# A change to a kernel

A Trainium2 kernel in raw Bass for eight cores. Each change is traced through the code before it is run; then its result is given, and at the end why.

## The reference

~~~python
import jax, jax.numpy as jnp
from jax import lax
import numpy as np
D_MODEL = 1024
BATCH = 4
SEQ = 4096
DEPTH = 1
CONV_DIM = D_MODEL
CONV_GROUPS = 8
CONV_K = 3
MLSTM_HEADS = 4
MLSTM_DQK = 128
MLSTM_DV = 256
MLSTM_DIM = MLSTM_HEADS * MLSTM_DV
CHUNK = 128
D_FF = 2816
N_MOD = 6
EPS = 1e-6
IN_SIZES = (CONV_DIM, CONV_DIM, CONV_DIM,
            MLSTM_HEADS * MLSTM_DQK, MLSTM_HEADS * MLSTM_DQK,
            MLSTM_DIM, MLSTM_DIM, MLSTM_HEADS, MLSTM_HEADS,
            D_MODEL, D_MODEL)
N_IN = 3 * CONV_DIM + 2 * MLSTM_HEADS * MLSTM_DQK + 2 * MLSTM_DIM + 2 * MLSTM_HEADS + 2 * D_MODEL
F_GATE_OFFSET = 3 * CONV_DIM + 2 * MLSTM_HEADS * MLSTM_DQK + 2 * MLSTM_DIM + MLSTM_HEADS
kernel_name = "hybrid_conv_mlstm_adaln_block"
def _split_points():
    pts, acc = [], 0
    for s in IN_SIZES[:-1]:
        acc += s
        pts.append(acc)
    return tuple(pts)
def rmsnorm(x, g):
    xf = x.astype(jnp.float32)
    y = xf * lax.rsqrt(jnp.mean(xf * xf, axis=-1, keepdims=True) + EPS)
    return (y * g.astype(jnp.float32)).astype(x.dtype)
def causal_dwconv(u, w):
    K = w.shape[0]
    S = u.shape[1]
    up = jnp.pad(u, ((0, 0), (K - 1, 0), (0, 0)))
    y = up[:, 0:S] * w[0]
    for j in range(1, K):
        y = y + up[:, j:j + S] * w[j]
    return y
def mlstm_chunkwise(q, k, v, i_raw, f_raw):
    B, H, S, DK = q.shape
    DV = v.shape[-1]
    L = CHUNK
    NC = S // L
    f32 = jnp.float32
    q = q.astype(f32).reshape(B, H, NC, L, DK) * (DK ** -0.5)
    k = k.astype(f32).reshape(B, H, NC, L, DK)
    v = v.astype(f32).reshape(B, H, NC, L, DV)
    log_i = i_raw.astype(f32).reshape(B, H, NC, L)
    log_f = jax.nn.log_sigmoid(f_raw.astype(f32)).reshape(B, H, NC, L)
    b = jnp.cumsum(log_f, axis=-1)
    g = b[..., -1]
    a = g[..., None] - b + log_i
    m_loc = jnp.max(a, axis=-1)
    w_loc = jnp.exp(a - m_loc[..., None])
    C_loc = jnp.einsum('bhcsk,bhcsv->bhckv', w_loc[..., None] * k, v)
    n_loc = jnp.einsum('bhcs,bhcsk->bhck', w_loc, k)
    def step(carry, xs):
        C, n, m = carry
        g_c, m_c, C_c, n_c = xs
        m_new = jnp.maximum(g_c + m, m_c)
        s_old = jnp.exp(g_c + m - m_new)
        s_new = jnp.exp(m_c - m_new)
        C_next = s_old[..., None, None] * C + s_new[..., None, None] * C_c
        n_next = s_old[..., None] * n + s_new[..., None] * n_c
        return (C_next, n_next, m_new), (C, n, m)
    init = (jnp.zeros((B, H, DK, DV), f32), jnp.zeros((B, H, DK), f32), jnp.zeros((B, H), f32))
    xs = (jnp.moveaxis(g, 2, 0), jnp.moveaxis(m_loc, 2, 0),
          jnp.moveaxis(C_loc, 2, 0), jnp.moveaxis(n_loc, 2, 0))
    _, (C_prev, n_prev, m_prev) = lax.scan(step, init, xs)
    C_prev = jnp.moveaxis(C_prev, 0, 2)
    n_prev = jnp.moveaxis(n_prev, 0, 2)
    m_prev = jnp.moveaxis(m_prev, 0, 2)
    tri = jnp.tril(jnp.ones((L, L), dtype=bool))
    Dlog = b[..., :, None] - b[..., None, :] + log_i[..., None, :]
    Dlog = jnp.where(tri, Dlog, -jnp.inf)
    inter = b + m_prev[..., None]
    m_t = jnp.maximum(inter, jnp.max(Dlog, axis=-1))
    wts = jnp.exp(Dlog - m_t[..., None]) * jnp.einsum('bhctk,bhcsk->bhcts', q, k)
    s_inter = jnp.exp(inter - m_t)
    num = jnp.einsum('bhcts,bhcsv->bhctv', wts, v) \
        + s_inter[..., None] * jnp.einsum('bhctk,bhckv->bhctv', q, C_prev)
    den = jnp.sum(wts, axis=-1) + s_inter * jnp.einsum('bhctk,bhck->bhct', q, n_prev)
    h = num / jnp.maximum(jnp.abs(den), jnp.exp(-m_t))[..., None]
    return h.reshape(B, H, S, DV)
def mixer(h, w_in, b_in, conv_mix_w, mlstm_head_g, w_proj_conv, w_proj_mlstm, w_out):
    B, S, _ = h.shape
    proj = h @ w_in + b_in
    xin, bg, cg, q, k, v, o, ig, fg, gate_c, gate_m = jnp.split(proj, _split_points(), axis=-1)
    y_conv = bg * causal_dwconv(cg * xin, conv_mix_w)
    p_conv = y_conv @ w_proj_conv
    H = MLSTM_HEADS
    to_heads = lambda t, d: t.reshape(B, S, H, d).transpose(0, 2, 1, 3)
    hm = mlstm_chunkwise(to_heads(q, MLSTM_DQK), to_heads(k, MLSTM_DQK), to_heads(v, MLSTM_DV),
                         ig.transpose(0, 2, 1), fg.transpose(0, 2, 1))
    hm = hm.transpose(0, 2, 1, 3).astype(h.dtype)
    hm = rmsnorm(hm, mlstm_head_g)
    hm = jax.nn.sigmoid(o).reshape(B, S, H, MLSTM_DV) * hm
    p_mlstm = hm.reshape(B, S, MLSTM_DIM) @ w_proj_mlstm
    z = jax.nn.sigmoid(gate_c) * p_conv + jax.nn.sigmoid(gate_m) * p_mlstm
    return z @ w_out
def conv_ffn(h, w_up, conv_ffn_w, w_down):
    up = h @ w_up
    a, gt = jnp.split(up, 2, axis=-1)
    a = causal_dwconv(a, conv_ffn_w)
    return (jax.nn.silu(a) * gt) @ w_down
def setup_inputs(seed: int = 0) -> dict:
    key = jax.random.key(seed)
    ks = jax.random.split(key, 20)
    f32 = jnp.float32
    nrm = lambda k, shape, scale: jax.random.normal(k, shape, f32) * scale
    b_in = nrm(ks[6], (DEPTH, N_IN), 0.01)
    f_bias = jnp.linspace(3.0, 6.0, MLSTM_HEADS, dtype=f32)
    b_in = b_in.at[:, F_GATE_OFFSET:F_GATE_OFFSET + MLSTM_HEADS].add(f_bias)
    return {
        "x": nrm(ks[0], (BATCH, SEQ, D_MODEL), 1.0),
        "c": nrm(ks[1], (BATCH, D_MODEL), 1.0),
        "w_ada": nrm(ks[2], (DEPTH, D_MODEL, N_MOD * D_MODEL), 0.5 * D_MODEL ** -0.5),
        "b_ada": nrm(ks[3], (DEPTH, N_MOD * D_MODEL), 0.01),
        "g_norm_mix": 1.0 + nrm(ks[4], (DEPTH, D_MODEL), 0.05),
        "w_in": nrm(ks[5], (DEPTH, D_MODEL, N_IN), D_MODEL ** -0.5),
        "b_in": b_in,
        "conv_mix_w": nrm(ks[7], (DEPTH, CONV_K, CONV_DIM), CONV_K ** -0.5),
        "mlstm_head_g": 1.0 + nrm(ks[8], (DEPTH, MLSTM_HEADS, MLSTM_DV), 0.05),
        "w_proj_conv": nrm(ks[9], (DEPTH, CONV_DIM, D_MODEL), CONV_DIM ** -0.5),
        "w_proj_mlstm": nrm(ks[10], (DEPTH, MLSTM_DIM, D_MODEL), MLSTM_DIM ** -0.5),
        "w_out": nrm(ks[11], (DEPTH, D_MODEL, D_MODEL), D_MODEL ** -0.5),
        "g_norm_ffn": 1.0 + nrm(ks[12], (DEPTH, D_MODEL), 0.05),
        "w_up": nrm(ks[13], (DEPTH, D_MODEL, 2 * D_FF), D_MODEL ** -0.5),
        "conv_ffn_w": nrm(ks[14], (DEPTH, CONV_K, D_FF), CONV_K ** -0.5),
        "w_down": nrm(ks[15], (DEPTH, D_FF, D_MODEL), D_FF ** -0.5),
        "g_final": 1.0 + nrm(ks[16], (D_MODEL,), 0.05),
    }
def reference(x, c, w_ada, b_ada, g_norm_mix, w_in, b_in, conv_mix_w, mlstm_head_g,
              w_proj_conv, w_proj_mlstm, w_out, g_norm_ffn, w_up, conv_ffn_w, w_down, g_final):
    for l in range(DEPTH):
        mod = jax.nn.silu(c) @ w_ada[l] + b_ada[l]
        sh1, sc1, gt1, sh2, sc2, gt2 = jnp.split(mod[:, None, :], N_MOD, axis=-1)
        h = rmsnorm(x, g_norm_mix[l]) * (1.0 + sc1) + sh1
        x = x + gt1 * mixer(h, w_in[l], b_in[l], conv_mix_w[l], mlstm_head_g[l],
                            w_proj_conv[l], w_proj_mlstm[l], w_out[l])
        h = rmsnorm(x, g_norm_ffn[l]) * (1.0 + sc2) + sh2
        x = x + gt2 * conv_ffn(h, w_up[l], conv_ffn_w[l], w_down[l])
    return rmsnorm(x, g_final)
~~~

## The kernel

This version passes the check below. Parts that the changes do not touch are left out, as marked.

~~~python
import itertools
import numpy as np
import concourse.bass as bass
import concourse.mybir as mybir
from concourse.bass_utils import run_bass_kernel_spmd
from contextlib import ExitStack
F32 = mybir.dt.float32
BF16 = mybir.dt.bfloat16
AF = mybir.ActivationFunctionType
ALU = mybir.AluOpType
AX = mybir.AxisListType
D = 1024
NIN = 8200
DFF = 2816
EPS = 1e-6
O_XIN, O_BG, O_CG, O_Q, O_K, O_V, O_O, O_IG, O_FG, O_GC, O_GM = 0, 1024, 2048, 3072, 3584, 4096, 5120, 6144, 6148, 6152, 7176
NSLOT = 6
NFF = 22
HAL = 4
NPF = 16
PLAST = 124
C0 = 16
NTP = C0 + 1024
PC_B, PC_ADA, PC_GMIX, PC_GFFN, PC_CW, PC_CWF, PC_GH, PC_BG, PC_FLAG, PC_C = 0, 56, 104, 112, 120, 144, 210, 218, 226, 227
NPC = 235
# ... lines 26 to 31 left out
def RL(name, n):
    return [Res(f"{name}{i}") for i in range(n)]
class Sched:
    def __init__(self, nc, es):
        self.nc = nc
        self.engs = {"pe": nc.tensor, "act": nc.scalar, "dve": nc.vector, "pool": nc.gpsimd, "sp": nc.sync}
        self.sem = {k: es.enter_context(nc.semaphore("s_" + k)) for k in self.engs}
# ... lines 39 to 46 left out
        for q in self.dq:
            for i, s in enumerate(self.dq[q]["sems"]):
                self.semobj[(q, i)] = s
    def _deps(self, e, reads, writes, own=False):
# ... lines 51 to 68 left out
    def _wait(self, e, deps):
        eng = self.engs[e]
        seen = self.seen[e]
        for k, v in deps.items():
            if seen.get(k, 0) >= v:
                continue
            eng.wait_ge(self.semobj[k], v)
            seen[k] = v
# ... lines 77 to 84 left out
    def op(self, e, fn, reads=(), writes=(), inc=True, own=False):
        self._wait(e, self._deps(e, reads, writes, own))
        ins = fn(self.engs[e])
        if inc:
            ins.then_inc(self.sem[e], 1)
            self.cnt[e] += 1
            self.pending[e] = False
            ev = (e, self.cnt[e])
        else:
            self.pending[e] = True
            ev = (e, self.cnt[e] + 1)
        self._mark(ev, reads, writes)
        return ins
    def dma(self, q, out, in_, reads=(), writes=(), **kw):
        dq = self.dq[q]
        i = dq["next"]
        dq["next"] = (i + 1) % len(dq["sems"])
        deps = self._deps(q, reads, writes)
        if dq["vals"][i] > 0:
            k = (q, i)
            if deps.get(k, 0) < dq["vals"][i]:
                deps[k] = dq["vals"][i]
        self._wait(q, deps)
        ins = self.engs[q].dma_start(out=out, in_=in_, **kw)
        ins.then_inc(dq["sems"][i], 16)
        dq["vals"][i] += 16
        self._mark(((q, i), dq["vals"][i]), reads, writes)
        return ins
    def reuse(self, news, olds):
        for n in news:
            for o in olds:
                if o.w is not None:
                    k, v = o.w
                    if n.r.get(k, 0) < v:
                        n.r[k] = v
                for k, v in o.r.items():
                    if n.r.get(k, 0) < v:
                        n.r[k] = v
    def barrier(self, engines=("pe", "act", "dve"), queues=("sp",)):
# ... lines 124 to 128 left out
        for e in engines:
            self._wait(e, {k: v for k, v in deps.items() if k != e or e in ("act", "dve")})
# ... lines 131 to 134 left out
def _build(plan, rec):
    nc = bass.Bass("TRN2", target_bir_lowering=False)
    dram = lambda name, shape, kind="ExternalInput": nc.dram_tensor(name, list(shape), F32, kind=kind).ap()
    x_d = dram("xin", [4096, D])
# ... lines 139 to 142 left out
    wg_d = dram("w_gate", [128, 64])
# ... lines 144 to 152 left out
    with ExitStack() as es:
        S = Sched(nc, es)
# ... lines 155 to 161 left out
        pcol = sb("pcol_t", [128, NPC])
        modc = sb("modc", [128, 48])
        G1 = sb("G1", [128, 8])
        G2 = sb("G2", [128, 8])
# ... lines 166 to 168 left out
        wgate = sb("wgate", [128, 8, 8], BF16)
        gt1bc = sb("gt1bc", [128, D], BF16)
        gt2bc = sb("gt2bc", [128, D], BF16)
# ... lines 172 to 178 left out
        wslot = [sb(f"wslot{i}", [128, 8, 512], BF16) for i in range(NSLOT)]
        xt = [sb(f"xt{i}", [128, D]) for i in range(2)]
        xnb = [sb(f"xnb{i}", [128, D], BF16) for i in range(4)]
# ... lines 182 to 188 left out
        psum = es.enter_context(nc.psum_tensor("psum", [128, 8, 512], F32))
# ... lines 190 to 197 left out
        def at(region, o, shape, dt=F32):
            n = 1
            for s_ in shape[1:]:
                n *= s_
            b0 = off[region] + o
            if dt == BF16:
                assert b0 % 4 == 0 and (n * 2) % 4 == 0, (region, o, shape)
                v = flat[0:shape[0], b0 // 4:b0 // 4 + n // 2].bitcast(BF16)
            else:
                v = flat[0:shape[0], b0 // 4:b0 // 4 + n]
            if len(shape) == 3:
                v = v.rearrange("p (a b) -> p a b", b=shape[2])
            elif len(shape) == 4:
                v = v.rearrange("p (a b c) -> p a b c", b=shape[2], c=shape[3])
            return v
        hT = at("A", 0, [128, 8, NTP], BF16)
        sgoT = at("B", 0, [128, 8, NTP], BF16)
        qT = at("C", 0, [128, 4, NTP], BF16)
        kT = at("C", 8320, [128, 4, NTP], BF16)
        zT = at("C", 0, [128, 8, NTP], BF16)
        ktok = at("D", 0, [128, 9, 512], BF16)
# ... lines 219 to 224 stand in the diff
        sgf_t = [at("F", 0, [128, NTP]), at("F", 8336, [128, NTP])]
        Sm = [at("F", 12512 + i * 1024, [128, 4, 128], BF16) for i in range(2)]
        Xs = [at("F", 14560, [128, 4, 257])]
        sg_t = [at("F", i * 2080, [128, NTP], BF16) for i in range(2)]
# ... lines 229 to 234 left out
        xnp = ([at("D", i * 2048, [128, D], BF16) for i in range(13)] + [at("E", i * 2048, [128, D], BF16) for i in range(3)])
        kwp = at("B", 0, [128, 16, 512], BF16)
        hTp = [at("F", i * 8192, [128, 8, 512], BF16) for i in range(2)]
        MT = at("F", 0, [128, 8, 512], BF16)
        nsb = at("F", 16384, [128, 512])
# ... lines 240 to 246 stand in the diff
        r_gt1, r_gt2, r_gfin, r_bv, r_bk, r_sqj, r_mc, r_uh, r_ah, r_y = (
            Res(n) for n in ("gt1", "gt2", "gfin", "bv", "bk", "sqj", "mc", "uh", "ah", "y"))
        r_C32, r_Cb = RL("C32_", 4), RL("Cb_", 4)
        r_stat = RL("stat", 64)
        r_ada1 = Res("ada1")
        state = {"bank": 0, "xt": 0, "xnb": 0, "stat": 0, "slot": 0, "resv": set()}
        def next_bank():
            b = state["bank"]
            while b in state["resv"]:
                b = (b + 1) % 8
            state["bank"] = (b + 1) % 8
            return b
# ... lines 259 to 263 left out
        def stat_col():
            c = state["stat"]
            state["stat"] = (c + 1) % 64
            return stat[:, c:c + 1], r_stat[c]
        def spec_src(spec):
# ... lines 269 to 275 stand in the diff
            _, _, kc, ncol = spec
# ... lines 277 to 283 stand in the diff
                W["issue"] += 1
        def load_w(name, t, kc=8, ncol=512):
            spec = (name, t, kc, ncol)
            if plan is None:
                rec.append(spec)
                i = state["slot"]
                state["slot"] = (i + 1) % NSLOT
                issue_w(i, spec)
                return i
            pump_w()
            k = W["use"]
            assert plan[k] == spec, (k, plan[k], spec)
            assert k in W["slot_of"], f"weight tile {k} {spec} has no slot"
            W["use"] += 1
            return W["slot_of"][k]
        def free_w(*slots):
            if plan is None:
                return
# ... lines 302 to 313 stand in the diff
                                               fill=0.0, base=0, channel_multiplier=1), reads=[r_const], writes=[r_const])
        S.op("pool", lambda e: e.memset(maskf[:], 1.0), writes=[r_const])
        S.op("pool", lambda e: e.affine_select(out=maskf[:], in_=maskf[:], pattern=[[1, 128]], compare_op=ALU.is_ge,
                                               fill=0.0, base=0, channel_multiplier=-1), reads=[r_const], writes=[r_const])
# ... lines 318 to 346 left out
        def ada_bcast(n, dst, r_dst, half):
            si = load_w("ada", n * T)
            row0 = half * 512 + (0 if n < 6 else 1024)
# ... lines 350 to 360 left out
        SH1, SH2 = 0, 24
# ... lines 362 to 371 left out
        def norm_to(src, r_src, dst, r_dst, p=128):
            rs, r_rs = rms_rstd(src, r_src, p)
            S.op("dve", lambda e: e.tensor_scalar(out=dst, in0=src, scalar1=rs, scalar2=None, op0=ALU.mult),
                 reads=list(r_src) + [r_rs], writes=[r_dst])
        def load_x(row0, p=128, after=()):
            i = state["xt"]
            state["xt"] = 1 - i
            S.dma("sp", xt[i][0:p, :], x_d[row0:row0 + p, :], reads=after, writes=[r_xt[i]])
            return i
        def xproc(row0, p=128, after=()):
            i = load_x(row0, p, after)
            j = state["xnb"]
# ... lines 384 to 390 stand in the diff
                c = 0
                for a, r_a, p in tiles:
                    S.op("pe", lambda e: e.matmul(psum[:, b, c:c + p], lhsT=a[0:p, k * 128:(k + 1) * 128], rhs=identb[0:p, 0:p], start=True, stop=True),
                         reads=[r_a, r_const], writes=[r_bank[b]], inc=(c + p == n))
                    c += p
                if k % 2 == 0:
                    S.op("act", lambda e: e.activation(out=dst[:, k, col0:col0 + n], in_=psum[:, b, 0:n], func=AF.Identity,
                                                       bias=modc[:, sh0 + k:sh0 + k + 1], scale=G[:, k:k + 1]),
                         reads=[r_bank[b], r_G, r_mod], writes=[r_dst[k]])
                else:
# ... lines 401 to 406 stand in the diff
        def proj_blocks(si, wcol0, src, reads_of, tbs, evac, ncol=512, after=None):
            wv = slot_view(si, 8, ncol)
            for (t0, n) in tbs:
                b = next_bank()
# ... lines 411 to 517 left out
        def gate_mm(src, r_src, c, cols, p, b):
            for k in range(8):
                S.op("pe", lambda e: e.matmul(psum[0:p, b, c * 8:c * 8 + 8], lhsT=src[:, k, cols:cols + p], rhs=wgate[:, k, :],
                                              start=(k == 0), stop=(k == 7)),
                     reads=[r_src[k], r_wgate], writes=[r_bank[b]], inc=(k == 7))
        def gate_evac(raw, r_raw, b, c0, c1, p):
            S.op("dve", lambda e: e.tensor_tensor(out=raw[0:p, c0:c1, :], in0=psum[0:p, b, c0 * 8:c1 * 8].rearrange("p (c g) -> p c g", g=8),
                                                  in1=pcol[0:p, PC_BG:PC_BG + 8].rearrange("p (o g) -> p o g", o=1).to_broadcast([p, c1 - c0, 8]),
# ... lines 526 to 545 stand in the diff
        state["resv"] = {GBK}
        si_k = load_w("in", IN_K)
        def tgroup(g):
            transp([(xnp[c], r_xnp[c], PLAST if c == NPF - 1 else 128) for c in range(g * 4, g * 4 + 4)], hTp[g % 2], 0, r_hTp[g % 2], G1, r_G1, SH1)
        def kproj(c):
# ... lines 551 to 553 left out
            b = next_bank()
            for k in range(8):
                S.op("pe", lambda e: e.matmul(psum[0:p, b, :], lhsT=src[:, k, o:o + p], rhs=wslot[si_k][:, k, :], start=(k == 0), stop=(k == 7)),
                     reads=[r_src[k], r_wslot[si_k]], writes=[r_bank[b]], inc=(k == 7))
# ... lines 558 to 571 stand in the diff
        def stage_layout(first):
# ... lines 573 to 597 stand in the diff
            for g, cs in enumerate(groups):
                for c in cs:
                    gate_mm(hT, r_h[g], c, chunks[c][0], chunks[c][1], b)
            c0 = 0
# ... lines 602 to 605 left out
        def run_stage(st, r_h, hooks):
            chunks, tbs, groups = LAY[st]
            nch = len(chunks)
            first = st == 0
            gof = {c: g for g, cs in enumerate(groups) for c in cs}
            NT = tbs[-1][0] + tbs[-1][1]
            T0 = tbs[0][0]
            def rd_h(k, t0, n):
                return [r_h[g][k] for g in sorted({gof[c] for c in hit(chunks, t0, n)})]
            def tbi(t0, n):
                return [i for i, (a, m) in enumerate(tbs) if a < t0 + n and t0 < a + m]
            r_q = [[Res(f"q{h}_{i}") for i in range(len(tbs))] for h in range(4)]
            r_k = [[Res(f"k{h}_{i}") for i in range(len(tbs))] for h in range(4)]
            r_ktok, r_v = RL("ktok", nch), RL("vaug", nch)
# ... lines 620 to 627 left out
            def evk(h):
                def f(b, t0, n):
                    S.op("act", lambda e: e.activation(out=kT[:, h, t0:t0 + n], in_=psum[:, b, 0:n], func=AF.Identity,
                                                       bias=pcol[:, PC_B + 28 + h:PC_B + 29 + h]),
                         reads=[r_bank[b], r_pc], writes=[r_k[h][tbi(t0, n)[0]]])
                return f
            def vproj(c, si_v):
                t0, p, _ = chunks[c]
# ... lines 636 to 672 left out
            def at_A(c):
                j = c % 2
                t0, p, _ = chunks[c]
# ... lines 676 to 683 left out
            def at_old(c):
# ... lines 685 to 688 left out
            def at_X(c):
                j = c % 2
                t0, p, _ = chunks[c]
# ... lines 692 to 698 left out
            def at_new(c):
# ... lines 700 to 707 left out
            def at_den(c):
                j = c % 2
                p = chunks[c][1]
                S.op("dve", lambda e: e.scalar_tensor_tensor(out=d4[j][0:p].rearrange("p (h o) -> p h o", o=1), in0=Xs[0][0:p, :, 256:257], scalar=-1.0,
                                                             in1=Xs[0][0:p, :, 256:257], op0=ALU.mult, op1=ALU.max),
                     reads=[r_Xs[0]], writes=[r_d4[j]])
# ... lines 714 to 736 stand in the diff
                j = c % 4
                t0, p, _ = chunks[c]
                for half in range(2):
                    b = next_bank()
# ... lines 741 to 751 left out
            def unit_o(j):
# ... lines 753 to 755 left out
                def ev(b, t0, n):
                    S.op("act", lambda e: e.activation(out=sgf_t[j % 2][:, t0:t0 + n], in_=psum[:, b, 0:n], func=AF.Sigmoid,
                                                       bias=pcol[:, PC_B + 48 + j:PC_B + 49 + j]), reads=[r_bank[b], r_pc], writes=[r_sgf[j % 2]])
# ... lines 759 to 764 left out
            r_yc = RL("yc", 8)
            S.reuse([r_xs, r_u, r_t3], hooks["F"] + r_sgf)
            S.reuse(r_yc, hooks["E"])
            def unit_x(j):
# ... lines 769 to 775 left out
                def after():
# ... lines 777 to 779 left out
            def unit_c(j):
# ... lines 781 to 784 left out
                         reads=[r_bank[b], r_pc, r_xs], writes=[r_u])
                def after():
                    if first:
                        S.op("dve", lambda e: e.tensor_scalar(out=u_t[:, 2 + T0:2 + T0 + HAL], in0=u_t[:, 2 + T0:2 + T0 + HAL],
# ... lines 789 to 795 stand in the diff
                                                                     in1=t3_t[:, T0:NT], op0=ALU.mult, op1=ALU.add), reads=[r_u, r_pc, r_t3], writes=[r_t3])
                    if j % 4 == 3:
                        free_w(cur[("c", j // 4)])
                yield from proj_blocks(cur[("c", j // 4)], (j % 4) * 128, hT, rd_h, tbs, ev, after=after)
            def unit_b(j):
# ... lines 801 to 804 left out
                def after():
# ... lines 806 to 820 left out
            S.reuse([r_bada], hooks["F"])
            units = [unit_x(0), unit_c(0)]
            for j in range(1, 8):
                units += [unit_x(j), unit_b(j - 1)] + ([unit_ada(j + 3)] if first else []) + [unit_c(j)]
# ... lines 825 to 834 stand in the diff
            for pos, _, fn, c in todo:
                while nd < pos:
                    if next(blocks, 0) == 0:
                        break
# ... lines 839 to 841 left out
                pass
            state["resv"] = set()
            r_sg, r_zc = RL("sg", 2), RL("zc", 2)
            S.reuse(r_sg + r_zc, [r_xs, r_u, r_t3] + r_Sm + r_Xs + r_sgf)
# ... lines 846 to 851 stand in the diff
                    si_gc, si_pc = load_w("in", IN_GC + (j // 4) * T), load_w("pc", (j // 4) * T)
                    si_gm, si_pm = load_w("in", IN_GM + (j // 4) * T), load_w("pm", (j // 4) * T)
                wc = (j % 4) * 128
                def ev_g(b, t0, n, col):
# ... lines 856 to 860 left out
                def ev_pm(b, t0, n):
                    S.op("dve", lambda e: e.tensor_tensor(out=sg[:, t0:t0 + n], in0=psum[:, b, 0:n], in1=sg[:, t0:t0 + n], op=ALU.mult),
                         reads=[r_bank[b], r_s], writes=[r_s])
                    S.op("dve", lambda e: e.tensor_tensor(out=zT[:, j, t0:t0 + n], in0=sg[:, t0:t0 + n], in1=zc[:, t0:t0 + n], op=ALU.add),
                         reads=[r_s, r_c], writes=[r_z[j][tbi(t0, n)[0]]])
                proj(si_gc, wc, hT, rd_h, tbs, lambda b, t0, n: ev_g(b, t0, n, 32 + j))
# ... lines 867 to 913 stand in the diff
            r_as, r_tf = RL("as", 2), RL("tf", 2)
            S.reuse(r_act[0:8], r_hm + r_sgo)
            S.reuse(r_act[8:16], [r for rr in r_z for r in rr])
            S.reuse(r_act[16:22] + r_as, r_sg + r_zc + [r_bada] + r_Sm + r_Xs)
            S.reuse(r_tf, r_yc)
            def up_a(j, si, parts):
# ... lines 920 to 932 left out
                cw = PC_CWF + j * 3
# ... lines 934 to 939 left out
            def up_g(j, si, parts):
                t3, r_t = t3f_t[j % 2], r_tf[j % 2]
                def ev(b, t0, n):
# ... lines 943 to 948 stand in the diff
            for j in range(NFF):
                if j % 4 == 0:
                    nc_ = min(4, NFF - j) * 128
# ... lines 952 to 961 stand in the diff
                if j == 1:
                    up_g(0, si_g, tbs)
                    prev = 1
                    continue
                up_a(j, si_a, tbs)
                if j % 4 == 3 or j == NFF - 1:
                    free_w(si_a)
# ... lines 969 to 993 stand in the diff
                    xv = x1v(c)
                    S.op("dve", lambda e: e.tensor_tensor(out=xv[:, i * 512:(i + 1) * 512], in0=psum[:, b, :], in1=xv[:, i * 512:(i + 1) * 512], op=ALU.add),
                         reads=[r_bank[b], r_x1[c]], writes=[r_x1[c]])
                    if i == 1:
                        rs, r_rs = rms_rstd(xv, [r_x1[c]])
                        S.op("dve", lambda e: e.scalar_tensor_tensor(out=xv, in0=xv, scalar=rs, in1=gfinbc[:], op0=ALU.mult, op1=ALU.mult),
# ... lines 1000 to 1008 stand in the diff
        sml = [sb(f"sml{i}", [128, 12]) for i in range(2)]
# ... lines 1010 to 1038 stand in the diff
        tbs0 = LAY[0][1]
        si_q = load_w("in", IN_Q)
        interleave(gates_prefix(NPF), [(lambda h=h: proj(si_q, h * 128, hT, rd_h, tbs0, evq(h))) for h in range(4)])
        free_w(si_q)
# ... lines 1043 to 1095 left out
        _, evq, evk, rd_h, ones_v, vproj = next(gen)
# ... lines 1097 to 1169 left out
    res = run_bass_kernel_spmd(nc, in_maps, core_ids=list(range(8)))
# ... lines 1171 to 1175 left out
~~~

## The check

Each version is built for the chip and then run in the instruction-level simulator with its race detector on. The run must end, and the outputs must be finite and agree with the reference within bounds. A version can fail by a data race, a semaphore race, a deadlock, NaN or inf, wrong values, a read of memory that it has not written, or a refusal by the build. The simulator fills memory that was never written with NaN and refuses most reads of bytes that still belong to an earlier tile.

## Change 1, to the kernel above

~~~diff
--- before.py
+++ after.py
@@ -219,6 +219,7 @@
         vaug = at("D", 9216, [128, 9, 4, 257], BF16)
         ycT = at("E", 0, [128, 8, NTP], BF16)
         x1 = at("D", 0, [128, 8, D])
+        xt += [at("C", i * 4096, [128, D]) for i in range(4)] + [at("A", i * 4096, [128, D]) for i in range(4)]
         xs_t = at("F", 0, [128, NTP])
         u_t = at("F", 4160, [128, NTP + 2])
         t3_t = at("F", 8336, [128, NTP])
@@ -240,7 +241,7 @@
         shn = [at("F", 18432 + i * 2048, [128, 512]) for i in range(2)]
         bkbc = at("E", 3 * 2048, [128, 512], BF16)
         r_wslot = RL("wslot", NSLOT)
-        r_xt = RL("xt", 2)
+        r_xt = RL("xt", 10)
         r_xnb = RL("xnb", 4)
         r_bank = RL("bank", 8)
         r_const, r_pc, r_mod, r_G1, r_G2, r_scol, r_wgate = (Res(n) for n in ("const", "pc", "mod", "G1", "G2", "scol", "wgate"))
@@ -269,7 +270,7 @@
             name, t, kc, ncol = spec
             src = {"ada": wada_d, "in": win_d, "pc": wpc_d, "pm": wpm_d, "out": wout_d, "ua": wua_d, "ug": wug_d, "dn": wdn_d}[name]
             return src[:, t:t + kc * ncol]
-        W = {"issue": 0, "use": 0, "free": list(range(NSLOT)), "slot_of": {}}
+        W = {"issue": 0, "use": 0, "free": list(range(NSLOT)), "slot_of": {}, "limit": 5}
         def slot_view(i, kc, ncol):
             return wslot[i][:].rearrange("p k n -> p (k n)")[:, 0:kc * ncol].rearrange("p (k n) -> p k n", n=ncol)
         def issue_w(i, spec):
@@ -277,7 +278,7 @@
             S.dma("pool", slot_view(i, kc, ncol).rearrange("p k n -> p (k n)"), spec_src(spec), writes=[r_wslot[i]],
                   max_dma_last_dim=8192)
         def pump_w():
-            while W["free"] and W["issue"] < len(plan):
+            while W["free"] and W["issue"] < min(W["limit"], len(plan)):
                 i = W["free"].pop(0)
                 issue_w(i, plan[W["issue"]])
                 W["slot_of"][W["issue"]] = i
@@ -302,12 +303,19 @@
             for i in slots:
                 W["free"].append(i)
             pump_w()
+        def allow_w(limit, res):
+            if plan is None:
+                return
+            k, v = res.w
+            S._wait("pool", {k: v})
+            W["limit"] = limit
+            pump_w()
         T = 4096
         IN_X, IN_B, IN_C, IN_Q, IN_K, IN_V, IN_O, IN_GC, IN_GM = (t * T for t in (0, 2, 4, 6, 7, 8, 10, 12, 14))
         S.dma("sp", pcol[:], pcol_d, writes=[r_pc])
+        S.dma("pool", wgate[:].rearrange("p k n -> p (k n)"), wg_d, writes=[r_wgate])
         if plan is not None:
             pump_w()
-        S.dma("pool", wgate[:].rearrange("p k n -> p (k n)"), wg_d, writes=[r_wgate])
         S.dma("pool", bkbc, brow_d[:, 0:512].partition_broadcast(128), writes=[r_bk])
         S.op("pool", lambda e: e.memset(identf[:], 1.0), writes=[r_const])
         S.op("pool", lambda e: e.affine_select(out=identf[:], in_=identf[:], pattern=[[-1, 128]], compare_op=ALU.is_equal,
@@ -384,7 +392,10 @@
             state["xnb"] = (j + 1) % 4
             norm_to(xt[i][0:p, :], [r_xt[i]], xnb[j][0:p, :], r_xnb[j], p)
             return j
-        def transp(tiles, dst, col0, r_dst, G, r_G, sh0):
+        def transp(*a):
+            for _ in transp_blocks(*a):
+                pass
+        def transp_blocks(tiles, dst, col0, r_dst, G, r_G, sh0):
             n = sum(p for _, _, p in tiles)
             for k in range(8):
                 b = next_bank()
@@ -401,6 +412,8 @@
                     S.op("dve", lambda e: e.tensor_scalar(out=dst[:, k, col0:col0 + n], in0=psum[:, b, 0:n], scalar1=G[:, k:k + 1],
                                                           scalar2=modc[:, sh0 + k:sh0 + k + 1], op0=ALU.mult, op1=ALU.add),
                          reads=[r_bank[b], r_G, r_mod], writes=[r_dst[k]])
+                if k in (3, 7):
+                    yield
         def proj(*a, **kw):
             for _ in proj_blocks(*a, **kw):
                 pass
@@ -526,20 +539,37 @@
                                                   op=ALU.add), reads=[r_bank[b], r_pc], writes=[r_raw])
         r_xnp, r_kwp = RL("xnp", NPF), RL("kwp", NPF)
         r_hTp = [[Res(f"hTp{i}_{k}") for k in range(8)] for i in range(2)]
-        def xprefix(c, after=()):
-            p = PLAST if c == NPF - 1 else 128
-            i = load_x(c * 128, p, after)
-            norm_to(xt[i][0:p, :], [r_xt[i]], xnp[c][0:p, :], r_xnp[c], p)
+        xseq = [(c * 128, PLAST if c == NPF - 1 else 128) for c in range(NPF)] + [(2048 - HAL, HAL)] + [(2048 + i * 128, 128) for i in range(8)]
+        xbuf = [n % 10 for n in range(NPF)] + [n % 6 for n in range(9)]
+        XQ = {"n": 0, "held": {}}
+        def ask_x(upto=len(xseq)):
+            while XQ["n"] < min(upto, len(xseq)) and xbuf[XQ["n"]] not in XQ["held"]:
+                n = XQ["n"]
+                i = xbuf[n]
+                row0, p = xseq[n]
+                S.dma("sp", xt[i][0:p, :], x_d[row0:row0 + p, :], writes=[r_xt[i]])
+                XQ["held"][i] = n
+                XQ["n"] += 1
+        def norm_x(n, dst, r_dst):
+            i = xbuf[n]
+            assert XQ["held"][i] == n
+            p = xseq[n][1]
+            norm_to(xt[i][0:p, :], [r_xt[i]], dst[0:p, :], r_dst, p)
+            del XQ["held"][i]
+            ask_x()
+        def xprefix(c):
+            norm_x(c, xnp[c], r_xnp[c])
         S.dma("pool", bvbc[:], brow_d[:, 512:1536].partition_broadcast(128), writes=[r_bv])
-        for c in range(2):
-            xprefix(c)
+        ask_x(4)
+        if plan is not None:
+            k_, v_ = r_wslot[W["slot_of"][2]].w
+            S._wait("sp", {k_: v_})
         ada_cols(2)
         ada_cols(3)
         ada_cols(0)
-        si_last = W["slot_of"][2] if plan is not None else 2
-        r_gate_x = r_wslot[si_last]
-        for c in range(2, 4):
-            xprefix(c, [r_gate_x])
+        ask_x()
+        for c in range(4):
+            xprefix(c)
         ada_cols(1)
         gain(G1, r_G1, 8, PC_GMIX)
         GBK = 7
@@ -558,14 +588,24 @@
             S.op("dve", lambda e: e.tensor_tensor(out=kwp[0:p, c, :], in0=psum[0:p, b, :], in1=bkbc[0:p, :], op=ALU.add),
                  reads=[r_bank[b], r_bk], writes=[r_kwp[c]])
             gate_mm(src, r_src, c, o, p, GBK)
+        front_tiles = []
+        def front_norm(f):
+            j = state["xnb"]
+            state["xnb"] = (j + 1) % 4
+            norm_x(NPF + f, xnb[j], r_xnb[j])
+            front_tiles.append((xnb[j], r_xnb[j], xseq[NPF + f][1]))
         tgroup(0)
         for g in range(4):
             for i in range(4):
-                if g < 3 and i < 4:
+                if g < 3:
                     xprefix(g * 4 + 4 + i)
+                elif i < 3:
+                    front_norm(i)
                 if g < 3 and i == 3:
                     tgroup(g + 1)
                 kproj(g * 4 + i)
+            if g == 1:
+                allow_w(6, r_xt[xbuf[13]])
         gate_evac(graw, r_graw, GBK, 0, NPF - 1, 128)
         gate_evac(graw, r_graw, GBK, NPF - 1, NPF, PLAST)
         state["resv"] = set()
@@ -573,25 +613,17 @@
             if first:
                 chunks = [(C0 - HAL, HAL, 2048 - HAL)] + [(C0 + i * 128, 128, 2048 + i * 128) for i in range(8)]
                 tbs = [(C0 - HAL, 512), (C0 - HAL + 512, 258), (C0 - HAL + 770, 258)]
-                groups = [[0], [1, 2, 3, 4], [5, 6, 7, 8]]
+                groups = [[0, 1, 2], [3, 4, 5], [6, 7, 8]]
             else:
                 chunks = [(C0 + i * 128, 128, 3072 + i * 128) for i in range(8)]
                 tbs = [(C0, 512), (C0 + 512, 512)]
-                groups = [[0, 1, 2, 3], [4, 5, 6, 7]]
+                groups = [[0, 1, 2], [3, 4, 5], [6, 7]]
             return chunks, tbs, groups
         LAY = [stage_layout(True), stage_layout(False)]
         def new_h(name, groups):
             return [[Res(f"{name}{g}_{k}") for k in range(8)] for g in range(len(groups))]
         def hit(chunks, t0, n):
             return [c for c, (a, p, _) in enumerate(chunks) if a < t0 + n and t0 < a + p]
-        def front(st, r_h, g):
-            chunks, _, groups = LAY[st]
-            tiles = []
-            for c in groups[g]:
-                t0, p, row0 = chunks[c]
-                j = xproc(row0, p)
-                tiles.append((xnb[j], r_xnb[j], p))
-            return lambda: transp(tiles, hT, chunks[groups[g][0]][0], r_h[g], G1, r_G1, SH1)
         def stage_gates(st, r_h):
             chunks, _, groups = LAY[st]
             b = next_bank()
@@ -714,23 +746,24 @@
                 S.op("dve", lambda e: e.tensor_tensor(out=d4[j][0:p], in0=d4[j][0:p], in1=dmin[0:p, c * 4:c * 4 + 4], op=ALU.max),
                      reads=[r_d4[j], r_gout], writes=[r_d4[j]])
                 S.op("dve", lambda e: e.reciprocal(out=d4[j][0:p], in_=d4[j][0:p]), reads=[r_d4[j]], writes=[r_d4[j]])
-            def at_sq(c):
+            def at_sq(c, hh):
                 j = c % 2
                 p = chunks[c][1]
-                for h in range(4):
+                for h in hh:
                     S.op("act", lambda e: e.activation(out=sqj[0:p, h * 256:(h + 1) * 256], in_=Xs[0][0:p, h, 0:256], func=AF.Square,
                                                        scale=d4[j][0:p, h:h + 1], accum_out=s4[j][0:p, h:h + 1]),
                          reads=[r_Xs[0], r_d4[j]], writes=[r_sqj, r_s4[j]])
-                S.op("act", lambda e: e.activation(out=s4[j][0:p], in_=s4[j][0:p], func=AF.Sqrt, scale=1.0 / 256, bias=EPS), reads=[r_s4[j]], writes=[r_s4[j]])
+                if 3 in hh:
+                    S.op("act", lambda e: e.activation(out=s4[j][0:p], in_=s4[j][0:p], func=AF.Sqrt, scale=1.0 / 256, bias=EPS), reads=[r_s4[j]], writes=[r_s4[j]])
             def at_f(c):
                 j = c % 2
                 p = chunks[c][1]
                 S.op("dve", lambda e: e.reciprocal(out=f4[j][0:p], in_=s4[j][0:p]), reads=[r_s4[j]], writes=[r_f4[j]])
                 S.op("dve", lambda e: e.tensor_tensor(out=f4[j][0:p], in0=f4[j][0:p], in1=d4[j][0:p], op=ALU.mult), reads=[r_f4[j], r_d4[j]], writes=[r_f4[j]])
-            def at_hm(c):
+            def at_hm(c, hh):
                 j, jh = c % 2, c % 4
                 p = chunks[c][1]
-                for h in range(4):
+                for h in hh:
                     S.op("act", lambda e: e.activation(out=hm[jh][0:p, h * 256:(h + 1) * 256], in_=Xs[0][0:p, h, 0:256], func=AF.Identity, scale=f4[j][0:p, h:h + 1]),
                          reads=[r_Xs[0], r_f4[j]], writes=[r_hmb[jh]])
             def at_D(c):
@@ -789,7 +822,7 @@
                                                               scalar1=pcol[:, PC_FLAG:PC_FLAG + 1], scalar2=None, op0=ALU.mult), reads=[r_u, r_pc], writes=[r_u])
                     S.op("dve", lambda e: e.tensor_copy(out=uhalo[:, j, :], in_=u_t[:, NT:NT + 2]), reads=[r_u], writes=[r_uh])
                     cw = PC_CW + j * 3
-                    S.op("act", lambda e: e.activation(out=t3_t[:, T0:NT], in_=u_t[:, 2 + T0:NT + 2], func=AF.Identity, scale=pcol[:, cw + 2:cw + 3]),
+                    S.op("dve", lambda e: e.tensor_scalar(out=t3_t[:, T0:NT], in0=u_t[:, 2 + T0:NT + 2], scalar1=pcol[:, cw + 2:cw + 3], scalar2=None, op0=ALU.mult),
                          reads=[r_u, r_pc], writes=[r_t3])
                     for s_ in (1, 0):
                         S.op("dve", lambda e: e.scalar_tensor_tensor(out=t3_t[:, T0:NT], in0=u_t[:, s_ + T0:NT + s_], scalar=pcol[:, cw + s_:cw + s_ + 1],
@@ -825,10 +858,12 @@
             units += ([unit_ada(11)] if first else []) + [unit_b(7)]
             nblk = 24 * len(tbs) + (8 if first else 0)
             blocks = itertools.chain(*units)
-            parts = [(0.0, at_K), (0.0, at_A), (0.3, at_X), (0.4, at_new), (0.4, at_den), (0.5, at_sq), (0.65, at_f), (0.75, at_hm), (1.3, at_D)]
-            per = nblk / (nch + 0.5)
+            lo, hi = (0, 1), (2, 3)
+            parts = [(-0.7, at_K), (-0.7, at_A), (0.2, at_X), (0.3, at_new), (0.3, at_den), (0.45, lambda c: at_sq(c, lo)), (0.55, lambda c: at_sq(c, hi)),
+                     (0.65, at_f), (0.75, lambda c: at_hm(c, lo)), (0.85, lambda c: at_hm(c, hi)), (1.45, at_D)]
+            per = nblk / (nch + 0.6)
             todo = [((c + f) * per, i, fn, c) for c in range(nch) for i, (f, fn) in enumerate(parts)]
-            todo += [((c + 0.6) * per, 99, at_old, c + 1) for c in range(-1, nch - 1)]
+            todo += [((c + 0.5) * per, 99, at_old, c + 1) for c in range(-1, nch - 1)]
             todo.sort(key=lambda t: t[:2])
             state["resv"] = set(range(XB, XB + 4))
             nd = 0
@@ -846,6 +881,20 @@
             r_z = [[Res(f"z{j}_{i}") for i in range(len(tbs))] for j in range(8)]
             for j in range(8):
                 S.reuse(r_z[j], [r for h in range(4) for r in r_q[h] + r_k[h]])
+            si_w = []
+            r_x1 = RL("x1_", nch)
+            def x1v(c):
+                ci = c - 1 if first else c
+                return x1[:, ci, :]
+            def ask_res(lo_, hi_):
+                for c in range(nch):
+                    t0, p, row0 = chunks[c]
+                    ci = c - 1 if first else c
+                    if p == 128 and lo_ <= ci < hi_:
+                        S.reuse([r_x1[c]], (r_ktok + r_v if ci < 7 else []) + (r_yc if ci >= 6 else []))
+                        S.dma("sp", x1[:, ci, :], x_d[row0:row0 + 128, :], writes=[r_x1[c]])
+            xi_halo = load_x(chunks[0][2], chunks[0][1]) if first else None
+            ask_res(0, 6)
             for j in range(8):
                 sg, zc, r_s, r_c = sg_t[j % 2], zc_t[j % 2], r_sg[j % 2], r_zc[j % 2]
                 if j % 4 == 0:
@@ -867,47 +916,58 @@
                 proj(si_pc, wc, ycT, lambda k, t0, n: [r_yc[k]], tbs, ev_pc)
                 if j % 4 == 3:
                     free_w(si_gc, si_pc)
+                if j == 7:
+                    ask_res(6, 8)
                 proj(si_gm, wc, hT, rd_h, tbs, lambda b, t0, n: ev_g(b, t0, n, 40 + j))
+                if j in (6, 7):
+                    i = j - 6
+                    si_w.append(load_w("out", i * T))
+                    S.op("dve", lambda e: e.tensor_tensor(out=wslot[si_w[i]][:], in0=wslot[si_w[i]][:],
+                                                          in1=gt1bc[:, i * 512:(i + 1) * 512].rearrange("p (o n) -> p o n", o=1).to_broadcast([128, 8, 512]),
+                                                          op=ALU.mult), reads=[r_wslot[si_w[i]], r_gt1], writes=[r_wslot[si_w[i]]])
                 proj(si_pm, wc, sgoT, lambda k, t0, n: [r_hm[c] for c in hit(chunks, t0, n)], tbs, ev_pm)
                 if j % 4 == 3:
                     free_w(si_gm, si_pm)
-            si_w = [load_w("out", i * T) for i in range(2)]
-            for i in range(2):
-                S.op("dve", lambda e: e.tensor_tensor(out=wslot[si_w[i]][:], in0=wslot[si_w[i]][:],
-                                                      in1=gt1bc[:, i * 512:(i + 1) * 512].rearrange("p (o n) -> p o n", o=1).to_broadcast([128, 8, 512]),
-                                                      op=ALU.mult), reads=[r_wslot[si_w[i]], r_gt1], writes=[r_wslot[si_w[i]]])
-            r_x1 = RL("x1_", nch)
-            S.reuse(r_x1, r_ktok + r_v + r_yc)
             r_h2 = new_h("h2", groups)
             for g in range(len(groups)):
                 S.reuse(r_h2[g], [r for gg in r_h for r in gg])
-            pend = None
-            def x1v(c):
-                ci = c - 1 if first else c
-                return x1[:, ci, :]
-            for g, cs in enumerate(groups):
-                tiles = []
-                for c in cs:
-                    t0, p, row0 = chunks[c]
-                    xi = load_x(row0, p)
-                    halo = p < 128
-                    dst, r_d = (xt[xi][0:p, :], r_xt[xi]) if halo else (x1v(c), r_x1[c])
-                    for i in range(2):
-                        b = next_bank()
-                        for k in range(8):
-                            S.op("pe", lambda e: e.matmul(psum[0:p, b, :], lhsT=zT[:, k, t0:t0 + p], rhs=wslot[si_w[i]][:, k, :], start=(k == 0), stop=(k == 7)),
-                                 reads=[r_z[k][q_] for q_ in tbi(t0, p)] + [r_wslot[si_w[i]]], writes=[r_bank[b]], inc=(k == 7))
-                        S.op("dve", lambda e: e.tensor_tensor(out=dst[:, i * 512:(i + 1) * 512], in0=psum[0:p, b, :], in1=xt[xi][0:p, i * 512:(i + 1) * 512],
-                                                              op=ALU.add), reads=[r_bank[b], r_xt[xi]], writes=[r_d])
-                    if pend is not None:
-                        pend()
-                        pend = None
-                    jx = state["xnb"]
-                    state["xnb"] = (jx + 1) % 4
-                    norm_to(dst, [r_d], xnb[jx][0:p, :], r_xnb[jx], p)
-                    tiles.append((xnb[jx], r_xnb[jx], p))
-                pend = (lambda tiles=tiles, g=g, cs=cs: transp(tiles, hT, chunks[cs[0]][0], r_h2[g], G2, r_G2, SH2))
-            free_w(*si_w)
+            tiles2 = [[] for _ in groups]
+            def out_chunk(g, c):
+                t0, p, row0 = chunks[c]
+                halo = p < 128
+                dst, r_d = (xt[xi_halo][0:p, :], r_xt[xi_halo]) if halo else (x1v(c), r_x1[c])
+                for i in range(2):
+                    b = next_bank()
+                    for k in range(8):
+                        S.op("pe", lambda e: e.matmul(psum[0:p, b, :], lhsT=zT[:, k, t0:t0 + p], rhs=wslot[si_w[i]][:, k, :], start=(k == 0), stop=(k == 7)),
+                             reads=[r_z[k][q_] for q_ in tbi(t0, p)] + [r_wslot[si_w[i]]], writes=[r_bank[b]], inc=(k == 7))
+                    S.op("dve", lambda e: e.tensor_tensor(out=dst[:, i * 512:(i + 1) * 512], in0=psum[0:p, b, :], in1=dst[:, i * 512:(i + 1) * 512],
+                                                          op=ALU.add), reads=[r_bank[b], r_d], writes=[r_d])
+                    if i == 0:
+                        yield
+                jx = state["xnb"]
+                state["xnb"] = (jx + 1) % 4
+                norm_to(dst, [r_d], xnb[jx][0:p, :], r_xnb[jx], p)
+                tiles2[g].append((xnb[jx], r_xnb[jx], p))
+                yield
+            def transp2(g):
+                yield from transp_blocks(tiles2[g], hT, chunks[groups[g][0]][0], r_h2[g], G2, r_G2, SH2)
+            def drain(*gens):
+                gens = list(gens)
+                while gens:
+                    for g_ in list(gens):
+                        try:
+                            next(g_)
+                        except StopIteration:
+                            gens.remove(g_)
+            rest = list(groups[2])
+            for i, c in enumerate(groups[0] + groups[1]):
+                if i == 4:
+                    drain(out_chunk(1, c), transp2(0))
+                else:
+                    drain(out_chunk(0 if i < 3 else 1, c))
+            while len(rest) > 1:
+                drain(out_chunk(2, rest.pop(0)))
             def rd_h2(k, t0, n):
                 return [r_h2[g][k] for g in sorted({gof[c] for c in hit(chunks, t0, n)})]
             r_act = RL("act", NFF)
@@ -943,6 +1003,16 @@
                     S.op("dve", lambda e: e.tensor_tensor(out=act_t[j][:, t0:t0 + n], in0=psum[:, b, 0:n], in1=t3[:, t0:t0 + n], op=ALU.mult),
                          reads=[r_bank[b], r_t], writes=[r_act[j]])
                 proj(si, (j % 4) * 128, hT, rd_h2, parts, ev, min(4, NFF - j // 4 * 4) * 128)
+            KS = [(0, 8), (8, 8), (16, 6)]
+            si_dn = [[], []]
+            def dn_tile(i):
+                k0, kn = KS[len(si_dn[i])]
+                s_ = load_w("dn", (i * 22 + k0) * 512, kn, 512)
+                si_dn[i].append(s_)
+                wv = slot_view(s_, kn, 512)
+                S.op("dve", lambda e: e.tensor_tensor(out=wv, in0=wv,
+                                                      in1=gt2bc[:, i * 512:(i + 1) * 512].rearrange("p (o n) -> p o n", o=1).to_broadcast([128, kn, 512]),
+                                                      op=ALU.mult), reads=[r_wslot[s_], r_gt2], writes=[r_wslot[s_]])
             head, tail = tbs[:1], tbs[1:]
             gsl = {}
             prev = None
@@ -952,10 +1022,11 @@
                     gsl[j // 4] = (load_w("ua", j * 1024, 8, nc_), load_w("ug", j * 1024, 8, nc_))
                 si_a, si_g = gsl[j // 4]
                 if j == 0:
+                    drain(out_chunk(2, rest.pop(0)), transp2(1))
+                    free_w(*si_w)
                     up_a(0, si_a, head)
                     up_a(1, si_a, head)
-                    pend()
-                    pend = None
+                    drain(transp2(2))
                     up_a(0, si_a, tail)
                     up_a(1, si_a, tail)
                     continue
@@ -969,25 +1040,20 @@
                 up_g(j - 1, gsl[(j - 1) // 4][1], tbs)
                 if (j - 1) % 4 == 3:
                     free_w(gsl[(j - 1) // 4][1])
+                if j == NFF - 1:
+                    dn_tile(0)
+            dn_tile(0)
             up_g(NFF - 1, gsl[(NFF - 1) // 4][1], tbs)
+            dn_tile(0)
             free_w(gsl[(NFF - 1) // 4][1])
-            KS = [(0, 8), (8, 8), (16, 6)]
             main = [c for c in range(nch) if chunks[c][1] == 128]
             jobs = hooks.get("during_down", lambda *_: [])([r for gg in r_h2 for r in gg])
             for i in range(2):
-                si_d = []
-                for k0, kn in KS:
-                    s_ = load_w("dn", (i * 22 + k0) * 512, kn, 512)
-                    si_d.append(s_)
-                    wv = slot_view(s_, kn, 512)
-                    S.op("dve", lambda e: e.tensor_tensor(out=wv, in0=wv,
-                                                          in1=gt2bc[:, i * 512:(i + 1) * 512].rearrange("p (o n) -> p o n", o=1).to_broadcast([128, kn, 512]),
-                                                          op=ALU.mult), reads=[r_wslot[s_], r_gt2], writes=[r_wslot[s_]])
                 for c in main:
                     t0 = chunks[c][0]
                     b = next_bank()
                     for jj in range(NFF):
-                        s_ = si_d[jj // 8]
+                        s_ = si_dn[i][jj // 8]
                         wv = slot_view(s_, KS[jj // 8][1], 512)
                         S.op("pe", lambda e: e.matmul(psum[:, b, :], lhsT=act_t[jj][:, t0:t0 + 128], rhs=wv[:, jj % 8, :], start=(jj == 0), stop=(jj == NFF - 1)),
                              reads=[r_act[jj], r_wslot[s_]], writes=[r_bank[b]], inc=(jj == NFF - 1))
@@ -1000,9 +1066,11 @@
                              reads=[r_x1[c], r_rs, r_gfin], writes=[r_x1[c]])
                         orow = chunks[c][2] - 2048
                         S.dma("sp", y_d[orow:orow + 128, :], xv, reads=[r_x1[c]], writes=[r_y])
-                    elif jobs:
+                    elif c in main[2:5]:
+                        dn_tile(1)
+                    if jobs:
                         jobs.pop(0)()
-                free_w(*si_d)
+                free_w(*si_dn[i])
             for jb in jobs:
                 jb()
             hooks["out"] = {"B": r_act[0:8], "C": r_act[8:16], "F": r_act[16:22] + r_as, "D": r_x1 + r_tf, "E": r_x1 + r_tf}
@@ -1010,29 +1078,36 @@
         r_h0 = new_h("h0_", LAY[0][2])
         S.dma("sp", gfinbc[:], gfin_d.partition_broadcast(128), writes=[r_gfin])
         for g in range(3):
-            front(0, r_h0, g)()
+            S.reuse(r_h0[g], r_xt[6:10])
+        for g in range(3):
+            tiles, front_tiles = front_tiles[0:3], front_tiles[3:]
+            if g == 0:
+                front_norm(3)
+            transp(tiles, hT, LAY[0][0][g * 3][0], r_h0[g], G1, r_G1, SH1)
+            for f in range(g * 3 + 4, min(g * 3 + 7, 9)):
+                front_norm(f)
+        allow_w(1 << 30, r_xt[xbuf[NPF + 8]])
         stage_gates(0, r_h0)
         r_pre = r_xnp + r_kwp + [r_bk]
-        hooks0 = {"B": r_kwp, "C": [], "D": r_xnp, "E": r_xnp + [r_bk], "F": [r for i in range(2) for r in r_hTp[i]]}
+        hooks0 = {"B": r_kwp, "C": r_xt[2:6], "D": r_xnp, "E": r_xnp + [r_bk], "F": [r for i in range(2) for r in r_hTp[i]]}
         r_h1 = new_h("h1_", LAY[1][2])
         def during_down(olds):
-            for g in range(2):
+            for g in range(3):
                 S.reuse(r_h1[g], olds)
-            jobs = []
-            for g in range(2):
-                chunks, _, groups = LAY[1]
+            chunks, _, groups = LAY[1]
+            seq, late = [], []
+            for g in range(3):
                 tiles = []
                 for c in groups[g]:
                     def one(c=c, tiles=tiles):
                         t0, p, row0 = chunks[c]
                         j = xproc(row0, p)
                         tiles.append((xnb[j], r_xnb[j], p))
-                    jobs.append(one)
-                def last(g=g, tiles=tiles, prev=jobs.pop()):
-                    prev()
-                    transp(tiles, hT, LAY[1][0][LAY[1][2][g][0]][0], r_h1[g], G1, r_G1, SH1)
-                jobs.append(last)
-            return jobs
+                    seq.append([one] + late)
+                    late = []
+                late = [lambda g=g, tiles=tiles: transp(tiles, hT, chunks[groups[g][0]][0], r_h1[g], G1, r_G1, SH1)]
+            seq.append(late)
+            return [lambda fs=fs: [f_() for f_ in fs] for fs in seq]
         hooks0["during_down"] = during_down
         gen = run_stage(0, r_h0, hooks0)
         _, evq, evk, rd_h, ones_v, vproj = next(gen)
~~~

### Trace

1. Hunks in order.
- `xt` gains four views in C and four in A (4096 bytes each); `r_xt` grows to 10.
- `W["limit"]` is 5 and `pump_w` obeys it; `allow_w` raises it. The `wgate` DMA moves ahead of the pump.
- `transp` wraps a new generator `transp_blocks`, which yields after k=3 and k=7.
- The x loads become a queue: `xseq`, `xbuf`, `XQ`, `ask_x`, `norm_x`, `front_norm`.
- Stage groups become threes; `front` is gone.
- `at_sq` and `at_hm` are split by heads, and the attention offsets move. One t3 op goes from ACT to DVE.
- Residual x is loaded into `x1` by `ask_res`; "out" weights load at j=6 and 7.
- The out projection becomes `out_chunk`, `transp2` and `drain`.
- `dn_tile` spreads the down-weight loads.
- The front and `during_down` are rewritten for groups of three.

2. Do the new xt views fit, and who owns the bytes? Four times 4096 is 16384. hT is 8·1040·2 = 16640 in A, and qT plus kT end at 8320+8320 = 16640 in C. A is handed over by `S.reuse(r_h0[g], r_xt[6:10])` before the front transposes, and C by `"C": r_xt[2:6]`. The line that consumes `hooks["C"]` is left out, so that part stays unproved.

3. x queue. `ask_x(4)` loads n=0..3; the sp wait on weight tile 2 refers to a DMA already issued by `pump_w` (limit 5 covers index 2). The next `ask_x()` loads n=4..9. Norm 0 frees buffer 0 for n=10, and norm 3 frees buffer 3 for n=13. After g=1, norms 4..11 are done; n=16 and 17 sit in buffers 0 and 1, and n=18 waits for buffer 2. So `r_xt[xbuf[13]]` is buffer 3 holding n=13, as intended. At the end n=24 is in buffer 2, matching `allow_w(1 << 30, r_xt[xbuf[NPF + 8]])`. Every awaited DMA was issued earlier, so no cycle appears here.

4. Front tiles against four `xnb` buffers, calling the first one 0. f=0,1,2 use 0,1,2 and f=3 uses 3; group 0 is transposed, then f=4,5,6 use 0,1,2. Group 1 takes f3,f4,f5 (3,0,1); after its transpose f7,f8 use 3,0. Group 2 takes f6,f7,f8 (2,3,0). Each overwrite follows the transpose that reads the old tile. Widths are 260 and 384, within a bank.

5. Weight slots. At j=4..7 gc, pc, gm and pm occupy four of six, so out0 and out1 take the two left. Freeing gc/pc and gm/pm gives ua0, ug0, ua1, ug1. At j=21 only ug5 is held, leaving five slots for dn; `up_g(21)` frees the sixth for the last dn tile. Three `dn_tile(0)` calls and three from `main[2:5]` make six. `assert k in W["slot_of"]` holds in this part.

6. Residual loads. vaug ends at 9216+9·4·257·2 = 27720. Chunk ci=5 ends at 24576, so ktok and v suffice. ci=6 spans 24576 to 28672 and gets both lists. ci=7 starts at 28672 and gets yc only. `ask_res(6, 8)` comes after the j=7 `proj(si_pc, ...)`, the last reader of ycT. The x1 loads are therefore ordered.

7. `out_chunk` uses the same four `xnb`: `state["xnb"] = (jx + 1) % 4`, with `xnb = [... for i in range(4)]`. Is each tile transposed before its buffer comes round again? Let s be the starting index. Chunks i=0..3 take s, s+1, s+2, s+3. Group 0 holds s, s+1, s+2 and has not been transposed when i=4 begins.

8. At i=4: `drain(out_chunk(1, c), transp2(0))`. Round 1: `out_chunk` does half 0 and yields; `transp2(0)` emits k=0..3 and yields. Round 2: `out_chunk` does half 1, then `norm_to(dst, [r_d], xnb[jx][0:p, :], ...)` with jx = s+4 = s mod 4, then yields. Only after that does `transp2(0)` emit k=4..7, whose `lhsT=a[0:p, ...]` for the first tile reads `xnb[s]`. That buffer now holds chunk 4. In stage 1 the tile is a full 128-token chunk, so features 512..1023 of chunk 0's h2 come from chunk 4. In stage 0 it is the 4-row halo.

9. Group 1 (chunks 3,4,5 at s+3, s, s+1). Stage 0 has `rest = [6, 7, 8]`; `while len(rest) > 1` runs 6 (s+2) and 7 (s+3) before `transp2(1)`. Chunk 7 overwrites chunk 3's tile entirely. Then `drain(out_chunk(2, rest.pop(0)), transp2(1))` puts chunk 8 in s, spoiling chunk 4's k=4..7. Stage 1: chunk 6 takes s+2, then chunk 7 takes s+3 inside the drain, spoiling half of chunk 3.

10. Does the tracking stop this, or make it a race? `_mark` records accesses in program order. The norm waits for the PE reads already emitted, and the later PE reads wait for that DVE write. Everything is ordered, merely with the wrong contents; the bytes are written and finite. So no race, NaN or stale read is reported, and the misplaced rows are ordinary normalised values.

11. Size. In stage 0 all 128 tokens of chunk 3 get another chunk's h2, and chunk 4 half of one; in stage 1 chunks 0 and 3 are half wrong. The FFN branch of these tokens is computed from the wrong tokens, scaled by gt2, and added to x1. That is far beyond rounding.

12. Remaining places. `during_down` runs `one(3)` then the group 0 transpose (buffers 0,1,2 read, 3 written), and `one(6)` goes to 2 while group 1 holds 3,0,1: safe. `up_a` head columns reach chunk 4 in stage 0 and chunk 3 in stage 1, groups 0 and 1, transposed by then. The t3 `tensor_scalar` is a plain SBUF DVE op. The Trainium skill's ScalarE page gives activation as `func(scale * in + bias)`, so Identity with scale equals that multiply. The moved `at_K` and `at_A` bodies are left out, so their buffer use cannot be judged.

13. Ranking: the `xnb` overwrite is certain on every schedule, since emission order fixes it, and nothing in the printed lines stops the run earlier. The forecast is a finished run with finite but wrong outputs.

Verdict before the run: it gives wrong values (chance of passing: 4 in 100).

### Result

The version gave wrong values.

~~~text
output 0 (4, 4096, 1024): relative error 1.348e-01 (under 2e-2 is asked for); farthest at (2, 360, 728): -0.3325522243976593 for 4.412951946258545
~~~

## Trying a fix

Steps 7 to 9 found it: row 360 lies in stage 0's chunk 3, whose `xnb` tile step 9 shows replaced whole, giving 1.348e-01 against 2e-2. Each group's `transp2` must be emitted before a norm reuses its buffer; reordering does this without more SBUF.

~~~diff
--- before.py
+++ after.py
@@ -964,9 +964,11 @@
             for i, c in enumerate(groups[0] + groups[1]):
                 if i == 4:
-                    drain(out_chunk(1, c), transp2(0))
+                    drain(transp2(0), out_chunk(1, c))
                 else:
                     drain(out_chunk(0 if i < 3 else 1, c))
+            tr1 = transp2(1)
             while len(rest) > 1:
-                drain(out_chunk(2, rest.pop(0)))
+                c = rest.pop(0)
+                drain(*([tr1] if c == groups[2][1] else []), out_chunk(2, c))
             def rd_h2(k, t0, n):
                 return [r_h2[g][k] for g in sorted({gof[c] for c in hit(chunks, t0, n)})]
@@ -1023,5 +1025,5 @@
                 si_a, si_g = gsl[j // 4]
                 if j == 0:
-                    drain(out_chunk(2, rest.pop(0)), transp2(1))
+                    drain(tr1, out_chunk(2, rest.pop(0)))
                     free_w(*si_w)
                     up_a(0, si_a, head)
~~~

With the transpose first in `drain`, k=4..7 precede the second half and norm of `out_chunk`. Group 0 is read before chunk 4, group 1 before chunk 7 in both stages, and group 2 before further norms. In stage 0 `tr1` is already exhausted at j=0, which `drain` accepts. Weight order and memory stay unchanged. The remaining risk is a second value error, likely only in the left-out attention bodies, hidden by the first. Chance of passing: 91 in 100.

The patched version passed the check.

The pass confirms the emission order as the fault; the patched version was not run on a chip. The patch cures it: every `drain` call that still has a transpose of group 0 or 1 to emit now puts its k=4..7 ahead of the norm, and `tr1` runs beside chunk 7 in both stages. In stage 0 it moves one interleave: `transp2(1)` runs beside chunk 7 instead of chunk 8, and chunk 8 drains alone at j=0. More `xnb` buffers would be another place, if SBUF has room. No other hunk was tested alone.

## Why change 1 failed

The deciding rule comes from the code: the last read of a tile in a rotating buffer must be emitted before the next norm into that buffer, since `op` waits only on accesses that `_mark` has already recorded, and it records them as they are emitted. Before the change, groups held at most four chunks, the number of `xnb` buffers, and `pend()` emitted the previous group's whole transpose before the next group's first `norm_to`. A chip executing the failing order would be harmed too.

The trace in hindsight. Steps 7 to 9 decided it: the buffer count, the two drain rounds at i == 4, and the `rest` loop all hold.

Step 2 (consumption of `hooks["C"]`) and the end of step 12 (bodies of `at_K` and `at_A`) stopped at left-out lines. The patched version keeps both unchanged, so the check found no fault there. No second fault showed.

To carry over. When straight-line code that fills a rotating buffer is split into interleaved generators, run the rounds by hand and check that each tile's last read is emitted before the write that reuses its buffer. Dependency tracking by emission order will not notice a swap.
